# A change to a kernel

A Trainium2 kernel in Tile. Each change is traced through the code before it is run; then its result is given, and at the end why.

## The inputs

From the reference program:

~~~python
D_MODEL = 1024
BATCH = 1
SEQ = 1024
DEPTH = 1
N_HEADS = 8
HEAD_DIM = 64
V_DIM = 2 * HEAD_DIM
ATTN_QK = N_HEADS * 2 * HEAD_DIM
ATTN_V = N_HEADS * V_DIM
Q_BLOCK = 128
POOL_WINDOWS = (2, 4, 8, 16)
N_POOL_GROUPS = len(POOL_WINDOWS)
POOL_GROUP_IN = 128
POOL_IN = N_POOL_GROUPS * POOL_GROUP_IN
POOL_GROUP_OUT = D_MODEL // N_POOL_GROUPS
N_BRANCHES = 2
IN_COLS = 2 * ATTN_QK + ATTN_V + POOL_IN + N_BRANCHES * D_MODEL
D_FF = -(-8 * D_MODEL // (3 * 256)) * 256
ALPHA = (2 * DEPTH) ** 0.25
BETA = (8 * DEPTH) ** -0.25
LN_EPS = 1e-5
RMS_EPS = 1e-5
N_MOD = 6
kernel_name = "hybrid_diffattn_multipool_deepnorm_block"
_first_inputs = setup_inputs
_drawn_inputs = setup_inputs
def setup_inputs(seed: int = 0) -> dict:
    key = jax.random.key(seed)
    ks = jax.random.split(key, 20)
    n = jax.random.normal
    f32 = jnp.float32
    L, D = DEPTH, D_MODEL
    return {
        "x": n(ks[0], (BATCH, SEQ, D), f32),
        "c": n(ks[1], (BATCH, D), f32),
        "w_ada": n(ks[2], (L, D, N_MOD * D), f32) * (0.5 * D ** -0.5),
        "b_ada": n(ks[3], (L, N_MOD * D), f32) * 0.01,
        "w_in": n(ks[4], (L, D, IN_COLS), f32) * D ** -0.5,
        "lambda_q1": n(ks[5], (L, HEAD_DIM), f32) * 0.1,
        "lambda_k1": n(ks[6], (L, HEAD_DIM), f32) * 0.1,
        "lambda_q2": n(ks[7], (L, HEAD_DIM), f32) * 0.1,
        "lambda_k2": n(ks[8], (L, HEAD_DIM), f32) * 0.1,
        "sub_g": 1.0 + 0.02 * n(ks[9], (L, V_DIM), f32),
        "w_pool": n(ks[10], (L, N_POOL_GROUPS, POOL_GROUP_IN, POOL_GROUP_OUT), f32) * POOL_GROUP_IN ** -0.5,
        "pool_scale": 1.0 + 0.1 * n(ks[11], (L, D), f32),
        "w_out": n(ks[12], (L, D, D), f32) * (BETA * D ** -0.5),
        "ln1_g": 1.0 + 0.02 * n(ks[13], (L, D), f32),
        "ln1_b": 0.02 * n(ks[14], (L, D), f32),
        "w_ffn_in": n(ks[15], (L, D, 2 * D_FF), f32) * D ** -0.5,
        "w_ffn_out": n(ks[16], (L, D_FF, D), f32) * (BETA * D_FF ** -0.5),
        "ln2_g": 1.0 + 0.02 * n(ks[17], (L, D), f32),
        "ln2_b": 0.02 * n(ks[18], (L, D), f32),
    }
def setup_inputs(seed=0):
    import zlib
    import numpy as np
    out = dict(_first_inputs(seed))
    spreads = {}
    factors = {'b_ada': 8.0,
     'lambda_q1': 200.0,
     'lambda_k1': 8.0,
     'lambda_q2': 8.0,
     'lambda_k2': 8.0,
     'sub_g': 46.866,
     'pool_scale': 24.286,
     'ln1_g': 21.752,
     'ln1_b': 21.79,
     'ln2_g': 24.916,
     'ln2_b': 24.381,
     'w_ffn_in': 4.001,
     'w_ffn_out': 3.888}
    for name, (base, spread) in spreads.items():
        noise = np.random.default_rng([zlib.crc32(name.encode()), seed]).standard_normal(out[name].shape)
        drawn = base * np.exp(spread * noise) if base else spread * noise
        out[name] = __import__('jax').numpy.asarray(drawn.astype(out[name].dtype))
    for name, factor in factors.items():
        out[name] = (out[name] * factor).astype(out[name].dtype)
    return out
def setup_inputs(seed=0):
    import zlib
    import numpy as np
    out = dict(_drawn_inputs(seed))
    spreads = {}
    factors = {'sub_g': 2.883, 'ln1_b': 2.696, 'ln2_g': 2.98, 'ln2_b': 2.963}
    for name, (base, spread) in spreads.items():
        noise = np.random.default_rng([zlib.crc32(name.encode()), seed]).standard_normal(out[name].shape)
        drawn = base * np.exp(spread * noise) if base else spread * noise
        out[name] = __import__('jax').numpy.asarray(drawn.astype(out[name].dtype))
    for name, factor in factors.items():
        out[name] = (out[name] * factor).astype(out[name].dtype)
    return out
~~~

## The kernel

This version passes the check below. Parts that the changes do not touch are left out, as marked.

~~~python
import math
from contextlib import ExitStack
import concourse.bass as bass
import concourse.tile as tile
from concourse import mybir
from concourse.masks import make_identity
from concourse._compat import with_exitstack
F32 = mybir.dt.float32
F32R = mybir.dt.float32r
F16 = mybir.dt.float16
I32 = mybir.dt.int32
AF = mybir.ActivationFunctionType
ALU = mybir.AluOpType
PSUM = bass.MemoryType.PSUM
DRAM = bass.MemoryType.DRAM
P = 128
S = 1024
D = 1024
KT = D // P
NH = 8
DH = 64
DFF = 2816
NF = DFF // P
HF = 512
ALPHA = 2.0 ** 0.25
EPS = 1e-5
LAMBDA_INIT = 0.8 - 0.6 * math.exp(0.0)
OSH = 2.0 ** -44
LAM_MAX = 1e26
# ... lines 30 to 36 left out
):
# ... lines 38 to 42 left out
    wfi = w_ffn_in[0]
    wfo = w_ffn_out[0]
    wo = w_out[0]
    const = ctx.enter_context(tc.tile_pool(name="const", bufs=1))
    small = ctx.enter_context(tc.tile_pool(name="small", bufs=3))
    big = ctx.enter_context(tc.tile_pool(name="big", bufs=1, reuse_waits="tile"))
    wp = ctx.enter_context(tc.tile_pool(name="wp", bufs=2, reuse_waits="tile"))
    pp = ctx.enter_context(tc.tile_pool(name="pp", bufs=1, space=PSUM))
    dram = ctx.enter_context(tc.tile_pool(name="dram", bufs=1, space=DRAM))
    def ps_s(nm):
        return pp.tile([P, 1024], F32, tag="s", bufs=2, name=nm)
    def ps_g(nm):
        return pp.tile([P, HF], F32, tag="x", bufs=4, name=nm)
    def ps_tr(nm):
        return pp.tile([P, 4, P], F32, tag="x", bufs=4, name=nm)
    ps_av = ps_g
    mixD = dram.tile([2, D, S], F32, tag="mixD", name="mixD")
    poolD = dram.tile([D, S], F32, tag="poolD", name="poolD")
    x1D = dram.tile([S, D], F32, tag="x1D", name="x1D")
    woD = dram.tile([D, D], F32, tag="woD", name="woD")
    midD = dram.tile([2, NF, P, HF], F32, tag="midD", name="midD")
    wfD = dram.tile([7, NF // 2, P, 2, HF], F32, tag="wfD", name="wfD")
    ident = const.tile([P, P], F32, name="ident")
    make_identity(nc, ident)
    ones = const.tile([P, P], F32, name="ones")
    nc.vector.memset(ones, 1.0)
    table = const.tile([P, 1920], F16, name="table")
    cols = const.tile([P, 57], F32, name="cols")
    cact = const.tile([P, KT], F32, name="cact")
    modc = const.tile([P, 48], F32, name="modc")
    psc = const.tile([P, KT], F32, name="psc")
    subc = const.tile([P, 1], F32, name="subc")
    nlam = const.tile([P, 1], F32, name="nlam")
    mhalf = const.tile([P, 4], F32, name="mhalf")
    nc.gpsimd.memset(mhalf, -0.5)
    def rsqrt(y, v, n, nm):
        nc.gpsimd.tensor_tensor(y, v, mhalf[:, 0:n], op=ALU.pow)
    def split(hi, lo, src, eng=None):
        nc.scalar.copy(hi, src)
        (eng or nc.vector).tensor_tensor(lo, src, hi.bitcast(F32), op=ALU.subtract)
    def mm3(ps, lh, ll, rh, rl, start, stop, skip=False):
        nc.tensor.matmul(ps, lh, rh, start=start, stop=False, skip_group_check=skip)
        nc.tensor.matmul(ps, lh, rl, start=False, stop=False, skip_group_check=skip)
        nc.tensor.matmul(ps, ll, rh, start=False, stop=stop, skip_group_check=skip)
    def load_raw(src, nm):
        raw = wp.tile([P, KT, P], F32, tag="raw", bufs=3, name=nm)
        nc.sync.dma_start(raw, src)
        return raw
    def wprep(src, nm, pool=None, pre="w", bufs=2, eng=None):
        raw = load_raw(src, nm + "_r")
        pool = pool or wp
        hi = pool.tile([P, KT, P], F32R, tag=pre + "hi", bufs=bufs, name=nm + "_h")
        lo = pool.tile([P, KT, P], F32R, tag=pre + "lo", bufs=bufs, name=nm + "_l")
        split(hi, lo, raw, eng)
        return hi, lo
    def wcols(w, c0):
        return w[:, c0:c0 + P].rearrange("(k p) c -> p k c", p=P)
    hT_h = big.tile([P, KT, S], F32R, tag="A", name="hT_h")
    hT_l = big.tile([P, KT, S], F32R, tag="B", name="hT_l")
    def proj(w, hf, nm):
        ps = ps_g(nm)
        hi, lo = w
        for k in range(KT):
            mm3(ps, hi[:, k, :], lo[:, k, :],
                hT_h[:, k, hf * HF:(hf + 1) * HF], hT_l[:, k, hf * HF:(hf + 1) * HF],
                k == 0, k == KT - 1)
        return ps
    def ln_stats(src, mv, nm):
        st = small.tile([P, 2, 6], F32, tag="bst", name=nm)
        for i in range(2):
            nc.vector.bn_stats(st[:, i, :], src[:, i * HF:(i + 1) * HF])
        nc.vector.bn_aggr(mv, st)
    def rstd_of(mv, n, nm):
        v = small.tile([P, n], F32, tag="rv%d" % n, name=nm + "_v")
        y = small.tile([P, n], F32, tag="ry%d" % n, bufs=4, name=nm + "_y")
        nc.gpsimd.tensor_scalar(v, mv, EPS, None, op0=ALU.add)
        rsqrt(y, v, n, nm)
        return y
    def norm(dst, src, nm):
        m = small.tile([P, 2], F32, tag="nmv", name=nm + "mv")
        ln_stats(src, m, nm + "st")
        r = rstd_of(m[:, 1:2], 1, nm + "rs")
        nc.vector.tensor_scalar(dst, src, m[:, 0:1], r, op0=ALU.subtract, op1=ALU.mult)
    def norm_affine(z, g, b, nm):
        m = small.tile([P, 2], F32, tag="nmv", name=nm + "mv")
        ln_stats(z, m, nm + "st")
        r = rstd_of(m[:, 1:2], 1, nm + "rs")
        nc.vector.scalar_tensor_tensor(z, z, m[:, 0:1], g, op0=ALU.subtract, op1=ALU.mult)
        nc.vector.scalar_tensor_tensor(z, z, r, b, op0=ALU.mult, op1=ALU.add)
    def finish(t, z, g, b):
        norm_affine(z, g, b, "n1_%d" % t)
        nc.sync.dma_start(x1D[t * P:(t + 1) * P, :], z)
    acc_tiles = {}
    def ada_step(j, k, pool):
        raw = wp.tile([P, D], F32, tag="raw", bufs=3, name="ada_%d_%d" % (j, k))
        nc.sync.dma_start(raw, wada[k * P:(k + 1) * P, j * D:(j + 1) * D])
        if k == 0:
            acc_tiles[j] = pool.tile([P, D], F32, tag="acc", bufs=1, name="acc%d" % j)
            nc.vector.tensor_scalar(acc_tiles[j], raw, cact[:, 0:1], None, op0=ALU.mult)
        else:
            nc.vector.scalar_tensor_tensor(acc_tiles[j], raw, cact[:, k:k + 1], acc_tiles[j],
                                           op0=ALU.mult, op1=ALU.add)
    def ada_fin(j):
        ps = ps_av("adaps%d" % j)
        for k in range(KT):
            nc.tensor.matmul(ps[:, k:k + 1], acc_tiles[j][:, k * P:(k + 1) * P], ones[:, 0:1],
                             start=True, stop=True)
        nc.vector.tensor_tensor(modc[:, j * KT:(j + 1) * KT], ps[:, 0:KT],
                                cols[:, j * KT:(j + 1) * KT], op=ALU.add)
        if j == 4:
            nc.vector.tensor_scalar(modc[:, j * KT:(j + 1) * KT], modc[:, j * KT:(j + 1) * KT],
                                    1.0, None, op0=ALU.add)
    def bcast_cols(ps, colv, n):
        for i in range(n):
            nc.tensor.matmul(ps[:, i * P:(i + 1) * P], colv[:, i:i + 1].to_broadcast((P, P)), ident,
                             start=True, stop=True, is_transpose=True)
    def bcast_row2(dst, j, banks):
        for i in range(2):
            bcast_cols(banks[i], modc[:, j * KT + 4 * i:j * KT + 4 * i + 4], 4)
            nc.scalar.copy(dst[:, i * HF:(i + 1) * HF], banks[i])
    def bcast_row(dst, j):
        for i in range(2):
            ps = ps_g("bps%d_%d" % (j, i))
            bcast_cols(ps, modc[:, j * KT + 4 * i:j * KT + 4 * i + 4], 4)
            nc.scalar.copy(dst[:, i * HF:(i + 1) * HF], ps)
    batch = [("u", 3, 3072 + 3 * P), ("u", 2, 3072 + 2 * P), ("q", 0, 0)]
    wb = {}
    with tc.tile_pool(name="pre", bufs=1, reuse_waits="tile") as pre:
        stage = pre.tile([P, P], F32, name="stage")
        stc = pre.tile([KT, P], F32, name="stc")
# ... lines 173 to 177 left out
        def ada_load(g):
            for nm, c0 in (("sc", D), ("sh", 0)):
                raw = pre.tile([P, KT, 256], F32, tag="x", bufs=6, name="r%s%d" % (nm, g))
                nc.sync.dma_start(raw, wada[:, c0 + g * 256:c0 + (g + 1) * 256].rearrange("(k p) c -> p k c", p=P))
                ada[nm, g] = raw
        xt = []
        for i in range(4):
            t = pre.tile([P, 2, D], F32, tag="x", bufs=6, name="x%d" % i)
# ... lines 186 to 191 left out
        ctanh = pre.tile([P, KT], F32, name="ctanh")
# ... lines 193 to 195 left out
        nT = pre.tile([P, KT, S], F32, name="nT")
        mv = [pre.tile([P, 2, 2], F32, tag="mv", bufs=4, name="mv%d" % b) for b in range(4)]
        rs = {}
        def x_stats(b):
            for i in range(2):
                ln_stats(xt[2 * b + i], mv[b][:, i, :], "xs%d" % (2 * b + i))
            rs[b] = rstd_of(mv[b][:, :, 1], 2, "rsx%d" % b)
        def x_norm(b):
            for i in range(2):
                ti = 2 * b + i
                nc.vector.tensor_scalar(xt[ti], xt[ti], mv[b][:, i, 0:1], rs[b][:, i:i + 1],
                                        op0=ALU.subtract, op1=ALU.mult)
                ps = ps_s("xtr%d" % ti).rearrange("p (a b) -> p a b", b=P)
                for k in range(KT):
                    nc.tensor.matmul(ps[:, k, :], xt[ti][:, k * P:(k + 1) * P], ident,
                                     start=True, stop=True, is_transpose=True)
                nc.scalar.copy(nT[:, :, ti * P:(ti + 1) * P], ps)
        accs, rows, psms = {}, {}, {}
        def ada_gemv(g, nms=("sc", "sh")):
            for nm in nms:
                accs[nm, g] = pre.tile([P, 256], F32, tag="a" + nm, bufs=2, name="a%s%d" % (nm, g))
            for kk in range(KT):
                for nm in nms:
                    raw, a = ada[nm, g], accs[nm, g]
                    if kk == 0:
                        nc.vector.tensor_scalar(a, raw[:, 0, :], cact[:, 0:1], None, op0=ALU.mult)
                    else:
                        nc.vector.scalar_tensor_tensor(a, raw[:, kk, :], cact[:, kk:kk + 1], a,
                                                       op0=ALU.mult, op1=ALU.add)
        def ada_gemv_pe(g, nm):
            ps = ps_g("gps%d" % g)
            for k in range(KT):
                nc.tensor.matmul(ps[0:1, 0:256], cact[:, k:k + 1], ada[nm, g][:, k, :],
                                 start=k == 0, stop=k == KT - 1)
            rows[nm, g] = pre.tile([1, 256], F32, tag="row", bufs=2, name="row%d" % g)
            nc.scalar.copy(rows[nm, g], ps[0:1, 0:256])
        def ada_cols(g, nms=("sc", "sh")):
            if g not in psms:
                psms[g] = ps_g("psm%d" % g)
            for nm in nms:
                for q in range(2):
                    o = psms[g][:, 2 * (nm == "sh") + q:2 * (nm == "sh") + q + 1]
                    qs = slice(q * P, (q + 1) * P)
                    if (nm, g) in rows:
                        nc.tensor.matmul(o, rows[nm, g][:, qs], ident[0:1, 0:1],
                                         start=True, stop=True, is_transpose=True)
                    else:
                        nc.tensor.matmul(o, accs[nm, g][:, qs], ones[:, 0:1], start=True, stop=True)
        def ada_h(g):
            psm = psms[g]
            ks = slice(2 * g, 2 * g + 2)
            kt_ = slice(KT + 2 * g, KT + 2 * g + 2)
            nc.vector.scalar_tensor_tensor(modc[:, kt_], psm[:, 0:2], 1.0, cols[:, kt_], op0=ALU.add, op1=ALU.add)
            nc.vector.tensor_tensor(modc[:, ks], psm[:, 2:4], cols[:, ks], op=ALU.add)
        def h_tile(k, eng=None):
            hfp = pre.tile([P, S], F32, tag="hf", bufs=2, name="hf%d" % k)
            nc.scalar.activation(hfp, nT[:, k, :], AF.Identity, bias=modc[:, k:k + 1],
                                 scale=modc[:, KT + k:KT + k + 1])
            split(hT_h[:, k, :], hT_l[:, k, :], hfp, eng)
        pb = {("u", 3): ps_s("pbu3"), ("u", 2): ps_s("pbu2")}
        pq = []
        def batch_mm(g0, n0=0, n1=6, step=1):
            if not pq:
                pq.extend((ps_g("pbq0"), ps_g("pbq1")))
            for k, (nm, g, _) in [(k, b) for k in (2 * g0, 2 * g0 + 1) for b in batch][n0:n1:step]:
                for hf in range(2):
                    cs = slice(hf * HF, (hf + 1) * HF)
                    ps = pq[hf] if nm == "q" else pb[nm, g][:, cs]
                    mm3(ps, wb[nm, g][0][:, k, :], wb[nm, g][1][:, k, :],
                        hT_h[:, k, cs], hT_l[:, k, cs], k == 0, k == KT - 1)
        def new_w(tag, nm, pool=wp, bufs=2):
            return pool.tile([P, KT, P], F32R, tag=tag, bufs=bufs, name=nm)
        def batch_w(n, raw):
            nm, gg, _ = batch[n]
            wb[nm, gg] = tuple(new_w(tg, "wb%d%s" % (n, tg), *((wp, 2) if n < 2 else (pre, 1))) for tg in ("whi", "wlo"))
            nc.scalar.copy(wb[nm, gg][0], raw)
        def batch_lo(n, raw):
            hi, lo = wb[batch[n][0:2]]
            nc.gpsimd.tensor_tensor(lo, raw, hi.bitcast(F32), op=ALU.subtract)
        def distances(i):
            it = pre.tile([P, 960], I32, tag="hf", bufs=2, name="it%d" % i)
            tf = pre.tile([P, 960], F32, tag="hf", bufs=2, name="tf%d" % i)
            nc.gpsimd.iota(it, pattern=[[-1, 960]], base=896 - 960 * i, channel_multiplier=1)
            nc.gpsimd.tensor_copy(tf, it)
            return tf
        def distances_end(i, tf):
            nc.vector.scalar_tensor_tensor(table[:, i * 960:(i + 1) * 960], tf, -1.0, tf,
                                           op0=ALU.mult, op1=ALU.min)
# ... lines 284 to 347 left out
        lamv = pre.tile([P, 4, DH], F32, name="lamv")
# ... lines 349 to 353 left out
        lp = pre.tile([P, 2, DH], F32, name="lp")
        l4 = lamv.rearrange("p (a b) d -> p a b d", b=2)
        nc.vector.tensor_tensor(lp, l4[:, :, 0, :], l4[:, :, 1, :], op=ALU.mult)
        le = pre.tile([P, 2], F32, name="le")
# ... lines 358 to 364 left out
    def stats_of(src, nm):
        st = small.tile([P, 2, 6], F32, tag="bst", name=nm + "st")
        for i in range(2):
            nc.vector.bn_stats(st[:, i, :], src[:, i * HF:(i + 1) * HF])
        return stats_end(st, nm)
    def stats_end(st, nm):
        m = small.tile([P, 2], F32, tag="smv", bufs=8, name=nm + "mv")
        r = small.tile([P, 1], F32, tag="srs", bufs=8, name=nm + "rs")
        nc.vector.bn_aggr(m, st)
        nc.gpsimd.tensor_scalar(r, m[:, 1:2], EPS, None, op0=ALU.add)
        rsqrt(r, r, 1, nm)
        return m, r
    def affine(z, st, g, b):
        m, r = st
        nc.vector.scalar_tensor_tensor(z, z, m[:, 0:1], g, op0=ALU.subtract, op1=ALU.mult)
        nc.vector.scalar_tensor_tensor(z, z, r, b, op0=ALU.mult, op1=ALU.add)
    tcol = lambda t: slice((t % 4) * P, (t % 4 + 1) * P)
    def turn(t, n2):
        pt = []
        if t == 7:
            p8 = ps_s("m2_7t")
            pt = [p8[:, k * P:(k + 1) * P] for k in range(KT)]
        else:
            for q in range(2):
                p4 = ps_tr("m2_%dt%d" % (t, q))
                pt += [p4[:, i, :] for i in range(4)]
        for k in range(KT):
            nc.tensor.matmul(pt[k], n2[:, k * P:(k + 1) * P], ident, start=True, stop=True, is_transpose=True)
        return pt
    def modulate(dst, pt):
        for k in range(KT):
            nc.scalar.activation(dst[:, k, :], pt[k], AF.Identity,
                                 bias=modc[:, 24 + k:25 + k], scale=modc[:, 32 + k:33 + k])
    def S2(t):
        s2_[t] = stats_of(zs[t], "m2_%d" % t)
    def N(t):
        n2_[t] = zs[t] if t < 4 else cp.tile([P, D], F32, tag="n2", bufs=2, name="m2_%dn" % t)
        m, r = s2_[t]
        nc.vector.tensor_scalar(n2_[t], zs[t], m[:, 0:1], r, op0=ALU.subtract, op1=ALU.mult)
    def T(t):
        pt_[t] = turn(t, n2_[t])
    def M(t):
        hf_[t] = hr[:, :, tcol(t)] if t > 3 else zs[t].rearrange("p (a b) -> p a b", b=P)
        modulate(hf_[t], pt_[t])
    with ExitStack() as ctx2:
        at1 = ctx2.enter_context(tc.tile_pool(name="at1", bufs=1, reuse_waits="tile"))
        kd, qd, vt, gate = {}, {}, {}, {}
        def evac_q(h, hf, ps):
            sc = 2.0 ** (h - 2)
            for m in range(2):
                r = slice(m * DH, (m + 1) * DH)
                o = slice((1 - m) * DH, (2 - m) * DH)
                t = at1.tile([P, 2, HF], F32R, tag="qd%d" % m, bufs=3, name="q%d_%d_%d" % (h, hf, m))
                nc.scalar.mul(t[r, 0, :], ps[r, :], sc)
                nc.vector.scalar_tensor_tensor(t[r, 1, :], ps[r, :], sc, t[r, 0, :].bitcast(F32),
                                               op0=ALU.mult, op1=ALU.subtract)
                nc.sync.dma_start(t[o].bitcast(F32), t[r].bitcast(F32))
                qd[h, hf, m] = t
        def evac_k(h, hf, ps):
            cs = slice(hf * HF, (hf + 1) * HF)
            for m in range(2):
                if hf == 0:
                    kd[h, m] = at1.tile([P, S], F32R, tag="kd%d" % m, bufs=2, name="k%d_%d" % (h, m))
                t = kd[h, m]
                r = slice(m * DH, (m + 1) * DH)
                o = slice((1 - m) * DH, (2 - m) * DH)
                nc.scalar.copy(t[r, cs], ps[r, :])
                nc.vector.tensor_tensor(t[o, cs], ps[r, :], t[r, cs].bitcast(F32), op=ALU.subtract)
        def evac_v(h, hf, ps):
            if hf == 0:
                vt[h] = (at1.tile([P, KT, P], F32R, tag="vh", name="vh%d" % h),
                         at1.tile([P, KT, P], F32R, tag="vl", name="vl%d" % h))
            vT = at1.tile([P, HF], F32, tag="vT", name="vT%d_%d" % (h, hf))
            nc.scalar.copy(vT, ps)
            pt = ps_g("vtr%d_%d" % (h, hf))
            for i in range(4):
                nc.tensor.matmul(pt[:, i * P:(i + 1) * P], vT[:, i * P:(i + 1) * P], ident,
                                 start=True, stop=True, is_transpose=True)
            ks = slice(4 * hf, 4 * hf + 4)
            split(vt[h][0][:, ks, :], vt[h][1][:, ks, :], pt.rearrange("p (a b) -> p a b", b=P))
        pool_on_right = tc.tile_pool(name="pl", bufs=1, side="right", reuse_waits="tile")
        with pool_on_right as pl:
            u, pc = {}, {}
            def u_evac(g, srcs):
                u[g] = pl.tile([P, S + 16], F32, tag="u", bufs=3, name="u%d" % g)
                nc.vector.memset(u[g][:, 0:8], 0.0)
                nc.vector.memset(u[g][:, S + 8:S + 16], 0.0)
                for hf in range(2):
                    nc.scalar.copy(u[g][:, 8 + hf * HF:8 + (hf + 1) * HF], srcs[hf])
            def window(g):
                hw = 1 << g
                ug = u[g]
                cur = pl.tile([P, S + 16], F32, tag="wa", name="wa%d" % g)
# ... lines 458 to 460 left out
                for lev in range(g):
                    nxt = pl.tile([P, S + 16], F32, tag="wb" if lev % 2 == 0 else "wa", name="w%d_%d" % (g, lev))
# ... lines 463 to 468 left out
                ed = small.tile([P, 16], F32, tag="ed", bufs=2, name="ed%d" % g)
# ... lines 470 to 477 left out
                ph = pl.tile([P, S], F32R, tag="ph", name="ph%d" % g)
                pll = pl.tile([P, S], F32R, tag="pl", name="pl%d" % g)
# ... lines 480 to 482 left out
            def wpool(g):
                wr = pl.tile([P, 256], F32, tag="wr", name="wr%d" % g)
                nc.sync.dma_start(wr, w_pool[0, g])
                wh = pl.tile([P, 256], F32R, tag="wh", name="wph%d" % g)
                wl = pl.tile([P, 256], F32R, tag="wl", name="wpl%d" % g)
                split(wh, wl, wr)
                wpl[g] = (wh, wl)
            def pool_mm(g):
                wh, wl = wpl[g]
                ph, pll = pc[g]
                for m in range(2):
                    mi = 2 * g + m
                    for hf in range(2):
# ... lines 496 to 499 left out
                        po_ = pl.tile([P, HF], F32, tag="po", bufs=3, name="po%d_%d" % (mi, hf))
# ... lines 501 to 527 left out
        at = ctx2.enter_context(tc.tile_pool(name="at2", bufs=1, reuse_waits="tile"))
        def evac_gate(which, h, hf, ps):
            if hf == 0:
                gate[which, h] = at.tile([P, S], F32, tag="gate%s" % which, name="g%s%d" % (which, h))
            nc.scalar.activation(gate[which, h][:, hf * HF:(hf + 1) * HF], ps, AF.Tanh, scale=0.5)
        def scores(h, j, zt):
# ... lines 534 to 536 left out
            for m in range(2):
# ... lines 538 to 545 left out
                t = at.tile([P, S], F32, tag="s%d" % m, bufs=2, name="e%d_%d_%d" % (h, j, m))
                nm = small.tile([P, 1], F32, tag="nm", bufs=6, name="nm%d_%d_%d" % (h, j, m))
# ... lines 548 to 552 left out
            c1 = small.tile([P, 1], F32, tag="c1", bufs=4, name="c1_%d_%d" % (h, j))
# ... lines 554 to 557 left out
        def transposes(h, j, a, aT):
            js = slice((j % 2) * P, (j % 2 + 1) * P)
            for q in range(2):
                pt = ps_tr("at%d_%d_%d" % (h, j, q))
                for i in range(4):
                    kt = 4 * q + i
                    nc.tensor.matmul(pt[:, i, :], a[:, kt * P:(kt + 1) * P], ident,
                                     start=True, stop=True, is_transpose=True)
                split(aT[0][:, 4 * q:4 * q + 4, js], aT[1][:, 4 * q:4 * q + 4, js], pt)
        def av(h, g, aT, o_sb, sq):
            ps = ps_av("av%d_%d" % (h, g))
            vh, vl = vt[h]
            for k in range(KT):
                mm3(ps[:, 0:256], vh[:, k, :], vl[:, k, :], aT[0][:, k, :], aT[1][:, k, :],
                    k == 0, k == KT - 1)
            gs = slice((g % 2) * 256, (g % 2 + 1) * 256)
            nc.scalar.copy(o_sb[:, gs], ps[:, 0:256])
            nc.scalar.activation(sq[:, gs], ps[:, 0:256], AF.Square, scale=OSH)
        def rms(h, hf, sq, zt):
# ... lines 577 to 581 left out
            ms = small.tile([P, 4], F32, tag="ms", name=nm + "s")
            nc.scalar.copy(ms, ps[:, 0:4])
            zz = small.tile([P, 4], F32, tag="zz", name=nm + "z")
            v = small.tile([P, 4], F32, tag="zv", name=nm + "v")
            mk = small.tile([P, 4], F32, tag="zm", name=nm + "m")
            f = small.tile([P, 4], F32, tag="zf", name=nm + "f")
# ... lines 588 to 599 left out
        def mix(h, hf, o_sb, f):
            cs = slice(hf * HF, (hf + 1) * HF)
            nm = "mx%d_%d" % (h, hf)
            pt = at.tile([P, HF], F32, tag="pt", bufs=1, name=nm + "p")
# ... lines 604 to 610 left out
            if h == NH - 1 and hf == 1:
                mh = at.tile([P, KT, 256], F32R, tag="aTh", name=nm + "h")
                mh = mh.rearrange("p a b -> p (a b)")[:, 0:S].rearrange("p (a b) -> p a b", a=2)
            else:
                mh = at.tile([P, 2, HF], F32R, tag="mh", name=nm + "h")
# ... lines 616 to 623 left out
        def prep(key, c0):
            if key[1] < NH and key not in wts:
                wts[key] = wprep(wcols(win, c0), "w%s%d" % key)
        def run(key, hf, ev):
            if key[1] < NH:
                ev(key[1], hf, proj(wts[key], hf, "p%s%d_%d" % (key + (hf,))))
# ... lines 630 to 632 left out
        def wo_scale(k):
            if k == 0:
                ypart["g1r"] = at.tile([P, D], F32, tag="acc", name="g1r")
                bcast_row(ypart["g1r"], 2)
            ks = slice(k * P, (k + 1) * P)
            raw = wp.tile([P, D], F32, tag="raw", bufs=3, name="wos%d" % k)
            nc.sync.dma_start(raw, wo[ks, :])
            nc.gpsimd.tensor_tensor(raw, raw, ypart["g1r"], op=ALU.mult)
            nc.sync.dma_start(woD[ks, :], raw)
        def wo_prep(k):
            if k == 0:
                ypart["w"] = (big.tile([P, KT, D], F32R, tag="A", name="wo_h"),
                              big.tile([P, KT, D], F32R, tag="B", name="wo_l"))
            raw = wp.tile([P, D], F32, tag="raw", bufs=3, name="wor%d" % k)
            nc.sync.dma_start(raw, woD[k * P:(k + 1) * P, :])
            split(ypart["w"][0][:, k, :], ypart["w"][1][:, k, :], raw, nc.gpsimd)
        def out_load(t, mt):
            ts_ = slice(t * P, (t + 1) * P)
            nk = KT - 1 if t < 6 else KT
            for a in range(2):
                nc.sync.dma_start(mt[a][:, 0:nk, :].bitcast(F32),
                                  mixD[a, 0:nk * P, ts_].rearrange("(k p) s -> p k s", p=P))
        def out_mm(t, mt, ps=None, hfs=(0, 1)):
            ps = ps_s("y%d" % t) if ps is None else ps
            mt = [[m[:, k, :] for k in range(KT)] for m in mt]
            if t < 6:
                for a in range(2):
                    mt[a][KT - 1] = ypart["mh" if t < 4 else "mh1"][:, a, t % 4 * P:(t % 4 + 1) * P]
            for hf in hfs:
                cs = slice(hf * HF, (hf + 1) * HF)
                for k in range(KT):
                    mm3(ps[:, cs], mt[0][k], mt[1][k],
                        ypart["w"][0][:, k, cs], ypart["w"][1][:, k, cs], k == 0, k == KT - 1)
            return ps
        def out_res(t, ps, z, xr=None):
            if xr is None:
                xr = wp.tile([P, D], F32, tag="raw", bufs=3, name="xr%d" % t)
            nc.sync.dma_start(xr, x2[t * P:(t + 1) * P, :])
            nc.vector.scalar_tensor_tensor(z, xr, ALPHA, ps, op0=ALU.mult, op1=ALU.add)
        def ln_rows():
            t = at.tile([P, 2, D], F32, tag="aTl", name="ln1r")
            nc.sync.dma_start(t[:, 0, :], ln1_g[0:1, :].to_broadcast((P, D)))
            nc.sync.dma_start(t[:, 1, :], ln1_b[0:1, :].to_broadcast((P, D)))
            ypart["ln1"] = (t[:, 0, :], t[:, 1, :])
        mts = {}
        def early_load(t):
            pool, tags, n = {0: (at1, ("kd0", "kd1"), 2), 1: (at1, ("qd0", "qd1"), 3), 4: (at1, ("vh", "vl"), 1),
                             5: (at, ("gatea", "gatep"), 1)}.get(t, (at, ("s0", "s1"), 2))
            mt = [pool.tile([P, KT, P], F32R, tag=tags[a], bufs=n, name="mt%d_%d" % (t, a)) for a in range(2)]
            mts[t] = mt
            out_load(t, mt)
        def early(t):
            ps = out_mm(t, mts[t])
            zs[t] = wp.tile([P, D], F32, tag="whi" if t % 2 == 0 else "wlo", bufs=2, name="z%d" % t)
            out_res(t, ps, zs[t])
        state = {}
        pend_av = []
        def rms_mix(h, hf, part):
            if h < 0:
                return
            o_sb, sq, zt = state[h, hf]
            if part == 0:
                state[h, hf, "f"] = rms(h, hf, sq, zt)
            else:
                mix(h, hf, o_sb, state[h, hf, "f"])
        for h in range(NH):
            if h == 0:
                zt = small.tile([P, 2, 8], F32, tag="zt", bufs=2, name="zt0")
# ... lines 701 to 744 left out
            for j in range(8):
                hf = j // 4
                if j % 4 == 0:
                    o_sb = at.tile([P, HF], F32, tag="o", bufs=2, name="o%d_%d" % (h, hf))
                    sq = at.tile([P, HF], F32, tag="sq", bufs=2, name="sq%d_%d" % (h, hf))
# ... lines 750 to 755 left out
                if j == 7 and not last:
                    zt = small.tile([P, 2, 8], F32, tag="zt", bufs=2, name="zt%d" % n)
# ... lines 758 to 767 left out
                if j % 2 == 0:
                    aT = (at.tile([P, KT, 256], F32R, tag="aTh", name="ah%d_%d" % (h, j)),
                          at.tile([P, KT, 256], F32R, tag="aTl", name="al%d_%d" % (h, j)))
# ... lines 771 to 778 left out
    ffp = hp.enter_context(tc.tile_pool(name="ffp", bufs=1, reuse_waits="tile"))
    h0h = ffp.tile([P, KT, HF], F32R, name="h0h")
    h0l = ffp.tile([P, KT, HF], F32R, name="h0l")
    zxs = ExitStack()
    zxp = zxs.enter_context(tc.tile_pool(name="zx", bufs=1, reuse_waits="tile"))
    zx = zxp.tile([P, 4, D], F32, name="zx")
    evp = hp.enter_context(tc.tile_pool(name="ev", bufs=1, side="right", reuse_waits="tile"))
    hrs = ExitStack()
    hrp = hrs.enter_context(tc.tile_pool(name="hr", bufs=1, side="right", reuse_waits="tile"))
    hr = hrp.tile([P, KT, HF], F32, name="hr")
    b11 = (h0h[:, 0:4, :], h0l[:, 0:4, :])
    b21 = (h0h[:, 4:8, :], h0l[:, 4:8, :])
    BR = 4
    chain = {}
    def prod(ps, w, x, start, stop):
        for k in range(4):
            mm3(ps, w[0][:, k, :], w[1][:, k, :], x[0][:, k, :], x[1][:, k, :],
                start and k == 0, stop and k == 3, True)
    def first_w(f, rawg, eng=None):
        w = (wp.tile([P, KT, P], F32R, tag="whi", bufs=2, name="wg%d_h" % f),
             wp.tile([P, KT, P], F32R, tag="wlo", bufs=2, name="wg%d_l" % f))
        split(*w, rawg, eng)
        return w
    def first_mm(f, w):
        a = ps_g("fa%d" % f)
        bc = ps_s("fb%d" % f)
        prod(a, [o[:, 0:4, :] for o in w], b11, True, False)
        prod(bc[:, 0:HF], [o[:, 4:8, :] for o in w], b21, True, True)
        chain[f] = (a, None, bc)
    def first_cp(f):
        a, _, bc = chain[f]
        p1 = evp.tile([P, HF], F32, tag="c11", bufs=4, name="p1_%d" % f)
        nc.scalar.copy(p1, a)
        chain[f] = (a, p1, bc)
    def first_add(f, keep):
        a, p1, bc = chain[f]
        nc.vector.tensor_tensor(p1, p1, bc[:, 0:HF], op=ALU.add)
        if not keep:
            chain[f] = (a, p1, None)
# ... lines 818 to 820 left out
    cp = cps.enter_context(tc.tile_pool(name="cp", bufs=1, reuse_waits="tile"))
    l1g = cp.tile([P, D], F32, name="l1g")
    l1b = cp.tile([P, D], F32, name="l1b")
# ... lines 824 to 826 left out
    for t in (6, 7):
        mt[t] = [cp.tile([P, KT, P], F32R, tag="mt%d" % a, bufs=2, name="mt%d_%d" % (t, a)) for a in range(2)]
        out_load(t, mt[t])
    xr = wp.tile([P, D], F32, tag="raw", bufs=3, name="xr4")
# ... lines 831 to 834 left out
    def rest_w(f, rawg, rawu, step):
        r11, r12, r21, r22 = rawg[:, 0:4, :], rawg[:, 4:8, :], rawu[:, 0:4, :], rawu[:, 4:8, :]
        if step == 0:
            ops_[f] = []
            ops_[f, "s"] = [evp.tile([P, 4, P], F32, tag="st", bufs=2, name="ws%d_%d" % (f, i)) for i in range(2)]
        def op_split(src):
            n = len(ops_[f])
            o = (fp.tile([P, 4, P], F32R, tag="oh", bufs=4, name="oh%d_%d" % (f, n)),
                 fp.tile([P, 4, P], F32R, tag="ol", bufs=4, name="ol%d_%d" % (f, n)))
            split(*o, src)
            ops_[f].append(o)
# ... lines 846 to 875 left out
        else:
            split(*cut(t4, t), f4_[t])
    f4_ = {}
    def R(t):
        out_res(t, y_[t], zs[t], xr)
    def S1(t):
        s1_[t] = stats_of(zs[t], "n1_%d" % t)
    def A(t):
        affine(zs[t], s1_[t], l1g, l1b)
        nc.sync.dma_start(x1D[t * P:(t + 1) * P, :], zs[t])
    def H(t, eng=None):
        split(h0h[:, :, tcol(t)], h0l[:, :, tcol(t)], hf_[t], eng)
    def X(t):
        js = tcol(t)
        x12, x22 = hr[:, 0:4, js], hr[:, 4:8, js]
        vec(x12, x12, b11[0][:, :, js].bitcast(F32), op=ALU.subtract)
        vec(x12, x12, b11[1][:, :, js].bitcast(F32), op=ALU.subtract)
    def big_ops():
        oA = big.tile([P, 4, 4, HF], F32R, tag="A", name="oA")
        oB = big.tile([P, 4, 4, HF], F32R, tag="B", name="oB")
        return (oA[:, 0], oA[:, 1]), (oA[:, 2], oA[:, 3]), (oB[:, 0], oB[:, 1]), (oB[:, 2], oB[:, 3])
    cut = lambda o, t: (o[0][:, :, tcol(t)], o[1][:, :, tcol(t)])
    tt2 = {}
    def B22h(t):
        nc.scalar.copy(cut(b22, t)[0], hr[:, 4:8, tcol(t)])
    def B22l(t):
        o = cut(b22, t)
        pol(o[1], hr[:, 4:8, tcol(t)], o[0].bitcast(F32), op=ALU.subtract)
    def X2(t):
        x12, x22 = hr[:, 0:4, tcol(t)], hr[:, 4:8, tcol(t)]
        tt2[t] = x22 if t < 7 else th_tile("t2s").rearrange("p (a b) -> p a b", b=P)
        vec(tt2[t], x22, x12, op=ALU.subtract)
    def X2h(t):
        nc.scalar.copy(cut(t2, t)[0], tt2[t])
    def X2l(t):
        o = cut(t2, t)
        vec(o[1], tt2[t], o[0].bitcast(F32), op=ALU.subtract)
    def rest_a(f):
        a, c11, bc = chain[f]
        c = (ps_s("fc%d" % f) if bc is None else bc)[:, HF:]
        prod(a, ops_[f][0], t2, False, False)
        u2 = ev_tile("u2_%d" % f)
        nc.scalar.copy(u2, a)
        prod(c, ops_[f][1], t1, True, False)
        p5 = ev_tile("p5_%d" % f)
        nc.scalar.copy(p5, c)
        chain[f] = a, c, c11, u2, p5
    def rest_b(f):
        a, c, c11, u2, p5 = chain.pop(f)
        ops = ops_.pop(f)
        prod(a, ops[2], t3, False, False)
        vec(p5, p5, a, op=ALU.add)
        prod(c, ops[3], b22, False, True)
        vec(u2, u2, c, op=ALU.add)
        prod(a, ops[4], t4, False, True)
        for half, (g, u) in enumerate(((c11, a), (u2, p5))):
            th = th_tile("th%d_%d" % (f, half))
            nc.scalar.activation(th, g, AF.Tanh, scale=0.5)
            nc.vector.scalar_tensor_tensor(th, th, 1.0, g, op0=ALU.add, op1=ALU.mult)
            nc.vector.scalar_tensor_tensor(th, th, 0.5, u, op0=ALU.mult, op1=ALU.mult)
            (nc.gpsimd if f == NF - 1 else nc.sync).dma_start(midD[half, f], th)
    with tc.manual_schedule(engines={nc.vector.engine, nc.gpsimd.engine, nc.tensor.engine, nc.scalar.engine}):
        H(0); H(1)
        R(4); S1(4); S2(3); A(4); N(3); S2(4); N(4)
        T(3); M(3)
        y_[6] = out_mm(6, mt[6], None, (0,))
        R(5); S1(5); H(2); A(5); S2(5); N(5); H(3)
        T(4); M(4)
        w_[0] = first_w(0, gload(0), nc.gpsimd)
        out_mm(6, mt[6], y_[6], (1,))
        T(5); M(5)
        R(6); S1(6); X(4); A(6); S2(6); X(5); N(6)
        w_[1] = first_w(1, gload(1), nc.gpsimd)
        y_[7] = out_mm(7, mt[7])
        t2, t3, t4, b22 = big_ops()
        T(6)
        B22h(4); B22h(5); M(6); B22l(4)
        R(7); S1(7); X2(4); X2h(4); B22h(6); B22l(5); B22l(6)
        first_mm(0, w_[0])
        first_cp(0)
        A(7); S2(7); X2(5); X2l(4)
        w_[2] = first_w(2, gload(2), nc.gpsimd)
        first_mm(1, w_[1])
        first_cp(1)
        X2h(5)
        N(7); first_add(0, False); T(7)
        w_[3] = first_w(3, gload(3), nc.gpsimd)
        M(7)
        cps.close()
        zxs.close()
        o1 = hp.enter_context(tc.tile_pool(name="o1", bufs=1, reuse_waits="tile")).tile([P, KT, HF], F32R, name="o1")
        t1 = (o1[:, 0:4, :], o1[:, 4:8, :])
        fp = hp.enter_context(tc.tile_pool(name="fp", bufs=1, reuse_waits="tile"))
        ev_tile = lambda nm: fp.tile([P, HF], F32, tag="ev", bufs=4, name=nm)
        th_tile = lambda nm: fp.tile([P, HF], F32, tag="th", bufs=4, name=nm)
        X(6); X2(6); X2l(5); X2h(6); X3(4, 0); X3(5, 0); X3(6, 0); X2l(6); first_add(1, False)
        rg0, ru0 = gload(0), uload(0)
        rest_w(0, rg0, ru0, 0)
        B22h(7); B22l(7)
        X3(4, 1); X3(5, 1)
        X(7); X2(7); X2h(7)
        rest_w(0, rg0, ru0, 1)
        X2l(7)
        rest_w(0, rg0, ru0, 2)
        X3(6, 1)
        first_mm(2, w_[2])
        first_cp(2)
        for t in range(4, 8):
            split(*cut(t1, t), hr[:, 0:4, tcol(t)])
        first_add(2, False)
        X3(7, 1)
        first_mm(3, w_[3])
        X3(4, 2); X3(5, 2); X3(6, 2); X3(7, 2)
        rest_w(0, rg0, ru0, 3)
        X3(7, 0)
        X3(4, 3); X3(5, 3); X3(6, 3); X3(7, 3)
        first_cp(3)
        rest_a(0)
        first_add(3, False)
        rest_w(0, rg0, ru0, 4)
        X3(4, 4); X3(5, 4); X3(6, 4); X3(7, 4)
        rest_w(0, rg0, ru0, 5)
    NK = NF // 2
    RING = ("whi", "wlo", "raw", "whi", "wlo", "raw", "raw")
    nring = [0]
    def fw_load(q, k):
        tag = RING[nring[0] % len(RING)]
        nring[0] += 1
        w = wp.tile([P, 2, HF], F32R, tag=tag, bufs=3 if tag == "raw" else 2, name="w%d_%d" % (q, k))
        nc.sync.dma_start(w.bitcast(F32), wfD[q - 1, k])
        return w
    def first_out():
        ws = [fw_load(2, k) for k in range(2)]
        m = wp.tile([P, 2, HF], F32, tag="raw", bufs=3, name="raw_m")
        nring[0] += 1
        nc.sync.dma_start(m, midD[0, NK:NK + 2].rearrange("f p c -> p f c"))
        ops = []
        for k in range(2):
            mo = [fp.tile([P, 4, P], F32R, tag=tag, bufs=4, name="m_%s%d" % (tag, k)).rearrange("p a b -> p (a b)")
                  for tag in ("oh", "ol")]
            split(mo[0], mo[1], m[:, k, :])
            ops.append((mo, ws[k]))
        return ops
    def fw_prep():
        def op(q, k, src):
            w = fwp.tile([P, 2, HF], F32R, tag="fwo", bufs=2, name="fw%d_%d" % (q, k))
            split(w[:, 0, :], w[:, 1, :], src)
            nc.sync.dma_start(wfD[q - 1, k], w.bitcast(F32))
        for k in range(NK):
            w11, w12, w21, w22 = [fwp.tile([P, HF], F32, tag="fw%d%d" % ij, bufs=1, name="fw%d%d_%d" % (*ij, k))
                                  for ij in ((0, 0), (0, 1), (1, 0), (1, 1))]
            for w, i, j in ((w11, 0, 0), (w12, 0, 1), (w21, 1, 0), (w22, 1, 1)):
                nc.sync.dma_start(w, wfo[(i * NK + k) * P:(i * NK + k + 1) * P, j * HF:(j + 1) * HF])
            yield
            op(2, k, w21)
            pol(w12, w12, w11, op=ALU.subtract)
            yield
            op(3, k, w22)
            pol(w22, w22, w12, op=ALU.subtract)
            yield
            op(1, k, w11)
            pol(w11, w22, w11, op=ALU.subtract)
            yield
            op(5, k, w12)
            pol(w21, w21, w22, op=ALU.subtract)
            yield
            op(6, k, w22)
            yield
            op(7, k, w11)
            yield
            op(4, k, w21)
            yield
    for f in range(NF):
        if f > 0:
            rawg, rawu = gload(f), uload(f)
        if f >= BR:
            first_mm(f, first_w(f, rawg))
            first_cp(f)
            first_add(f, True)
        if f > 0:
            for step in range(6):
                rest_w(f, rawg, rawu, step)
            rest_a(f)
        if f == NF - 1:
            out_ops = first_out()
        rest_b(f)
        if f == 0:
            hrs.close()
            fwp = hp.enter_context(tc.tile_pool(name="fwp", bufs=1, side="right", reuse_waits="tile"))
            prep = fw_prep()
        else:
            for _ in range(8 * NK * f // (NF - 2) - 8 * NK * (f - 1) // (NF - 2)):
                next(prep, None)
    hp.close()
    mA = big.tile([P, 16, HF], F32, tag="A", name="mA")
    mB = big.tile([P, 16, HF], F32, tag="B", name="mB")
    with tc.tile_pool(name="fo", bufs=1, reuse_waits="tile") as fo:
        m12 = fo.tile([P, NK, HF], F32, name="m12")
        m11, m21 = mA[:, 0:NK, :], mB[:, 0:NK, :]
        opt = lambda tag, nm: fo.tile([P, HF], F32R, tag=tag, bufs=4, name=nm)
        zlo = fo.tile([P, 4, D], F32, name="zlo")
        e3 = fo.tile([P, 4, HF], F32, name="e3")
        m22 = fo.tile([P, NK, HF], F32, name="m22")
        flat = lambda x: x.rearrange("p a b -> p (a b)")
        g2r, l2g = flat(mA[:, 11:13, :]), flat(mA[:, 13:15, :])
        l2b, xr = flat(mB[:, 11:13, :]), flat(mB[:, 13:15, :])
        zhi = m12[:, 0:8, :].rearrange("p (a b) c -> p a (b c)", b=2)
        lo_, hi_ = slice(0, HF), slice(HF, D)
        a = [ps_g("oa%d" % t) for t in range(4)]
        b = []
        for t in range(2):
            s_ = ps_s("ob%d" % t)
            b += [s_[:, 0:HF], s_[:, HF:]]
        ops, src = {(2, k): out_ops[k] for k in range(2)}, {}
        ws = {}
        def loads(q, k):
            ws[q, k] = fw_load(q, k)
        def sums(q, k):
            if k % 2:
                return
            n = min(2, NK - k)
            m11_, m12_, m21_, m22_ = [m[:, k:k + n, :] for m in (m11, m12, m21, m22)]
            if q == 2:
                r = m12_
            elif q == 1:
                r = m11_
            elif q == 5:
                pol(m21_, m21_, m22_, op=ALU.add)
                r = m21_
            elif q == 6:
                pol(m11_, m21_, m11_, op=ALU.subtract)
                r = m11_
            elif q == 3:
                pol(m12_, m12_, m11_, op=ALU.subtract)
                r = m12_
            elif q == 7:
                pol(m11_, m22_, m11_, op=ALU.subtract)
                r = m11_
            else:
                r = m22_
            for i in range(n):
                src[q, k + i] = r[:, i, :]
        def splits(q, k):
            nm = "%d_%d" % (q, k)
            m = opt("moh", "moh" + nm), opt("mol", "mol" + nm)
            split(m[0], m[1], src[q, k])
            ops[q, k] = (m, ws[q, k])
        def x1load(t, cs, xr):
            nc.sync.dma_start(xr, x1D[t * P:(t + 1) * P, cs])
            return xr
        def residual(z, c, cs, xr):
            vec(z, c, g2r[:, cs], op=ALU.mult)
            nc.vector.scalar_tensor_tensor(z, xr, ALPHA, z, op0=ALU.mult, op1=ALU.add)
        def shift(st):
            m, r = st
            nm = small.tile([P, 1], F32, tag="snm", bufs=4, name="nmr")
            pol(nm, m[:, 0:1], r, op=ALU.mult)
            nc.gpsimd.tensor_scalar(nm, nm, -1.0, None, op0=ALU.mult)
            return m, r, nm
        def norm_act(z, st):
            nc.scalar.activation(z, z, AF.Identity, bias=st[2], scale=st[1])
        def gain_pool(z, cs):
            pol(z, z, l2g[:, cs], op=ALU.mult)
            pol(z, z, l2b[:, cs], op=ALU.add)
        def zl(t):
            residual(zlo[:, t, lo_], zlo[:, t, lo_], lo_, x1load(t, lo_, xr[:, t % 2 * HF:t % 2 * HF + HF]))
        def zr(t):
            residual(zlo[:, t, hi_], zlo[:, t, hi_], hi_, x1load(t, hi_, xr[:, t % 2 * HF:t % 2 * HF + HF]))
            st_[t] = shift(stats_of(zlo[:, t, :], "n2_%d" % t))
        def zn(t):
            norm_act(zlo[:, t, :], st_[t])
        def zo(t):
            gain_pool(zlo[:, t, :], slice(0, D))
            nc.sync.dma_start(out2[t * P:(t + 1) * P, :], zlo[:, t, :])
        bst = {}
        def c22(t):
            z = zhi[:, t, hi_]
            residual(z, z, hi_, m11[:, 4 + t, :])
            bst[t] = e3[:, t, 0:12].rearrange("p (a b) -> p a b", b=6)
            nc.vector.bn_stats(bst[t][:, 1, :], z)
        def last_stats(t):
            z = zhi[:, t, lo_]
            residual(z, a[t], lo_, m11[:, t, :])
            nc.vector.bn_stats(bst[t][:, 0, :], z)
        def last_norm(t):
            st_[4 + t] = stats_end(bst[t], "n2_%d" % (4 + t))
            if t < 3:
                st_[4 + t] = shift(st_[4 + t])
        def last_half(t, cs, ap):
            z = zhi[:, t, cs]
            if ap:
                norm_act(z, st_[4 + t])
                gain_pool(z, cs)
            else:
                affine(z, st_[4 + t][0:2], l2g[:, cs], l2b[:, cs])
            (nc.scalar if cs is hi_ else nc.sync).dma_start(out2[(4 + t) * P:(5 + t) * P, cs], z)
        st_ = {}
        def chunk(dst, half, k0, p, e, q):
            q.dma_start(dst[:, p:e, :], midD[half, k0 + p:k0 + e].rearrange("f p c -> p f c"))
        xh = [xr[:, 0:HF], xr[:, HF:]]
        hooks = {}
        def hook(q, k, fn, *args):
            hooks.setdefault((q, k), []).append((fn, args))
        hook(2, 4, bcast_row2, g2r, 5, a[2:4])
        for k, (p, e) in ((1, (0, 4)), (5, (4, NK))):
            hook(1, k, chunk, m21, 1, 0, p, e, nc.gpsimd)
            hook(1, k, chunk, m22, 1, NK, p, e, nc.gpsimd)
        hook(1, 6, nc.sync.dma_start, l2g, ln2_g[0:1, :].to_broadcast((P, D)))
        hook(1, 6, nc.sync.dma_start, l2b, ln2_b[0:1, :].to_broadcast((P, D)))
# ... lines 1185 to 1227 left out
        def go(q, k, t):
            m, w = ops[q, k]
            ts_ = slice(t * P, (t + 1) * P)
            acc = b if q in (2, 5, 3) else a
            mm3(acc[t], m[0][:, ts_], m[1][:, ts_], w[:, 0, :], w[:, 1, :],
                q in first_ and k == 0, q in final and k == NK - 1, True)
        steps = [(q, k) for q in (2, 1, 5, 6, 3, 7, 4) for k in range(NK)]
        with tc.manual_schedule(engines={nc.sync.engine, nc.scalar.engine, nc.vector.engine, nc.tensor.engine,
                                         nc.gpsimd.engine}):
            for p, e in ((2, 6), (6, NK - 1), (0, 2)):
                chunk(m12, 0, NK, p, e, nc.sync)
            chunk(m12, 0, NK, NK - 1, NK, nc.gpsimd)
            for p, e in ((0, 4), (4, NK)):
                chunk(m11, 0, 0, p, e, nc.gpsimd)
            for i in range(-6, len(steps)):
# ... lines 1243 to 1245 left out
                for fn, ahead in ((loads, 6), (sums, 4), (splits, 3)):
                    if 2 <= i + ahead < len(steps):
                        if fn is not sums and n and k == NK - 1:
                            behind.append((fn, steps[i + ahead]))
                        else:
                            fn(*steps[i + ahead])
                if i < 0:
                    continue
                if k < NK - n:
                    for t in range(4):
                        go(q, k, t)
                for fn, args in hooks.get((q, k), ()):
                    fn(*args)
                if k == NK - 1:
                    for t in range(4):
                        for kk in range(NK - n, NK):
                            go(q, kk, t)
                        evac(q, t)
                    for fn, step in behind:
                        fn(*step)
_INS = ['x', 'c', 'w_ada', 'b_ada', 'w_in', 'lambda_q1', 'lambda_k1', 'lambda_q2', 'lambda_k2', 'sub_g',
        'w_pool', 'pool_scale', 'w_out', 'ln1_g', 'ln1_b', 'w_ffn_in', 'w_ffn_out', 'ln2_g', 'ln2_b']
_OUTS = [((1, 1024, 1024), 'float32')]
def kernel(**inputs):
# ... lines 1270 to 1276 left out
    for name in _INS:
        a = _np.ascontiguousarray(inputs[name])
        arrays[f"in_{name}_dram"] = a
        args.append(nc.dram_tensor(f"in_{name}_dram", a.shape, _mybir.dt.from_np(a.dtype), kind="ExternalInput").ap())
    for i, (shape, dtype) in enumerate(_OUTS):
        dt = _mybir.dt.from_np(_np.dtype(dtype))
        args.append(nc.dram_tensor(f"out_{i}_dram", shape, dt, kind="ExternalOutput").ap())
# ... lines 1284 to 1289 left out
~~~

## The check

Each version is built for the chip and then run in the instruction-level simulator with its race detector on. The run must end, and the outputs must be finite and agree with the reference within bounds. A version can fail by a data race, a semaphore race, a deadlock, NaN or inf, wrong values, a read of memory that it has not written, or a refusal by the build. The simulator fills memory that was never written with NaN and refuses most reads of bytes that still belong to an earlier tile. Tile gives a tile its slot at its first write; tiles of one tag take their slots in the order in which the code first writes them, while other ready work may be reordered; a deadlock over slots is found when the kernel is built. The race detector takes semaphore waits and drains, with what follows from them, as order. Queue order serves between TensorE's matmuls and transposes, except in the row-tile case below; on another engine it does not order a compute instruction's write after an earlier compute instruction's read, whatever the distance. It also counts as data races, when nothing orders them, two engines on one PSUM bank and 32-partition quadrant, reads included; two matmuls from different row tiles of one tiling mode into one bank and quadrant; and two Pool instructions in which different Q7 cores both read or both write the same 16 partitions, the cores being counted from each operand's start partition. A wait on an engine's compute instruction covers its earlier compute instructions. Most reads of SBUF or PSUM bytes last written under another tensor's name are refused, padding included.

## Change 1, to the kernel above

~~~diff
--- before.py
+++ after.py
@@ -1018,14 +1018,14 @@
         return ops
     def fw_prep():
         def op(q, k, src):
-            w = fwp.tile([P, 2, HF], F32R, tag="fwo", bufs=2, name="fw%d_%d" % (q, k))
+            w = fwp.tile([P, 2, HF], F32R, tag="fwo", bufs=4, name="fw%d_%d" % (q, k))
             split(w[:, 0, :], w[:, 1, :], src)
-            nc.sync.dma_start(wfD[q - 1, k], w.bitcast(F32))
+            nc.scalar.dma_start(wfD[q - 1, k], w.bitcast(F32))
         for k in range(NK):
             w11, w12, w21, w22 = [fwp.tile([P, HF], F32, tag="fw%d%d" % ij, bufs=1, name="fw%d%d_%d" % (*ij, k))
                                   for ij in ((0, 0), (0, 1), (1, 0), (1, 1))]
             for w, i, j in ((w11, 0, 0), (w12, 0, 1), (w21, 1, 0), (w22, 1, 1)):
-                nc.sync.dma_start(w, wfo[(i * NK + k) * P:(i * NK + k + 1) * P, j * HF:(j + 1) * HF])
+                nc.scalar.dma_start(w, wfo[(i * NK + k) * P:(i * NK + k + 1) * P, j * HF:(j + 1) * HF])
             yield
             op(2, k, w21)
             pol(w12, w12, w11, op=ALU.subtract)
~~~

### Trace

1. The diff, in order.
 - `fw_prep.op`: tag `fwo` of pool `fwp` goes from `bufs=2` to `bufs=4`; tile shape `[P, 2, HF]` F32R is unchanged.
 - `op`'s store to `wfD[q - 1, k]` moves from the sync queue to the scalar queue.
 - The four loads of `wfo` quarters into `fw00`, `fw01`, `fw10`, `fw11` move to the scalar queue. No PSUM, index or shape changes.

2. Queue legality. Is a DMA from ScalarE allowed here? The Trainium skill's DMA page puts SP and ACT both on the hardware descriptor path, where a cast is not permitted. The loads are F32 to F32. The store reads `w.bitcast(F32)` into F32 `wfD`, so no cast appears. Rows are 128 partitions with contiguous runs, far below the descriptor limit. The move is legal.

3. Ordering of the store. Does `wfD[q - 1, k]` still reach `fw_load` in order? For q=2, k=0, `split` writes both halves of `w`, the scalar DMA reads them, and `fw_load(2, 0)` later reads `wfD[1, 0]` from sync. `wfD` is a Tile DRAM tile, so its write-then-read dependency becomes a semaphore wait whichever queue issues the store. Queue order was not what held it.

4. Could the scalar queue form a cycle? At k=1 the load of `w11` needs the slot of tag `fw00` (`bufs=1`), whose last reader is `op(7, 0, w11)`: a ScalarE copy and a subtract, both coded earlier. The load of `w21` waits for `op(4, 0, w21)`, also earlier. The store waits for the vector subtract in `split`, which needs only `src` and the copy before it. Each of these waits points back in code order, from k=0 through k=10; ScalarE may stall, but none of these edges returns forward.

5. Slots of `fwo`. With seven operands per k, uses run 2, 3, 1, 5, 6, 7, 4; at four slots the fifth use (q=6) waits for the store of q=2, coded earlier. Rotation is sound. The remaining question is bytes.

6. Size of `fwp`. One `fwo` tile is 2*512*4 = 4096 bytes per partition. Before: 2*4096 + 4*2048 = 16384, precisely the size of `hr` (8*512*4 = 16384), which `hrs.close()` releases on the right side just before `fwp` opens. After: 4*4096 + 4*2048 = 24576. The pool no longer fits in the place of `hr`; is there 8192 bytes elsewhere?

7. Pools live when `fwp` opens, bytes per partition:
 - `big`: tags A and B, 32768 each = 65536.
 - `wp`: `raw` 3*4096, `whi` 2*4096, `wlo` 2*4096 = 28672.
 - `ffp`: `h0h`, `h0l` = 32768.
 - `o1`: 16384.
 - `fp`: `ev`, `th`, `oh`, `ol`, each 4*2048 = 32768.
 - `evp`: `c11` 4*2048 plus `st` 2*2048 = 12288.
 These sum to 188416. `const` printed tiles, padded to 32 bytes: 512+512+3840+256+32+192+32+32+32+32 = 5472. `small` printed tags come to about 2400. Without `fwp` the total is about 196290.

8. Against the limit. The SBUF page gives trn2 224 KiB active less 16 KiB of descriptor scratch, about 208 KiB = 212992. Before: 196290 + 16384 = about 212670, which fits by a few hundred bytes. After: 196290 + 24576 = about 220870, over by about 7.7 KiB. Uncertainty in `small` is hundreds of bytes and cannot recover that; unseen tags would only add.

9. Could something be freed first? `cps.close()` and `zxs.close()` released `cp` and `zx`, but their 32768 + 16384 bytes were re-used by `fp` and `o1`, the same 49152. `ffp`, `o1`, `fp` and `evp` live on `hp`, closed only after the `for f in range(NF)` loop; `rest_a` and `rest_b` use `t1`, `ops_` and `c11` until f=21. The earlier phase, with `zx`, `cp` and `hr`, fills the same total, which corroborates the limit. Nothing is free.

10. Weighing. The queue moves close under Tile's tracked dependencies and the legality of ACT DMAs. The added two `fwo` slots need 8192 bytes where about 300 remain. Pool space is settled while building, so that comes before any simulated instruction and on every schedule. The forecast is a build refusal for lack of SBUF space.

Verdict before the run: the build refuses it (chance of passing: 4 in 100).

### Result

The version was refused by the build.

~~~text
ValueError: Not enough space for pool "fwp" with 24 kb per partition, max_allocated=0 in MemoryType.SB. There was 16.125 kb per partition left
  Pool allocated at kernel.py:1064
  line 1285, in kernel: encoder_block_kernel(tc, *args)
~~~

## Trying a fix

Steps 6 and 8 of the trace found this: pool "fwp" asks 24 kb, four `fwo` slots plus four quarter tiles, against 16.125 kb left. `bufs=4` set it off. Three slots need 20 kb; only two fit, while the queue moves are no fault.

~~~diff
--- before.py
+++ after.py
@@ -1019,5 +1019,5 @@
     def fw_prep():
         def op(q, k, src):
-            w = fwp.tile([P, 2, HF], F32R, tag="fwo", bufs=4, name="fw%d_%d" % (q, k))
+            w = fwp.tile([P, 2, HF], F32R, tag="fwo", bufs=2, name="fw%d_%d" % (q, k))
             split(w[:, 0, :], w[:, 1, :], src)
             nc.scalar.dma_start(wfD[q - 1, k], w.bitcast(F32))
~~~

With two `fwo` slots the pool takes 8 + 8 = 16 kb, which fits 16.125 kb. The loads and stores stay on the scalar queue. The new risk is a slot cycle there: the third operand's ScalarE copy waits for the first operand's store, now on the same engine. That store is coded earlier and for its data waits only for its own copy and subtract, so no cycle shows. Tile still orders `wfD` by semaphores. Chance of passing: 92 in 100.

The patched version passed the check.

The run confirms that two `fwo` slots let the pool fit and that the four loads and seven stores of each `k` pass the check from the scalar queue; the patched version was not run on a chip. The patch cures the fault. It gives up the deeper `fwo` ring, so the third operand again waits for the first one's store, and it keeps both queue moves. No other printed place needs mending.

## Why change 1 failed

The deciding rule is that a pool must fit in the space left per partition when it is opened. The message gives that space, and the code gives the sizes. Before the change `fwp` had exactly the size of `hr`, whose pool `hrs.close()` releases on the same side just before; the pools on `hp` stay open until after the loop.

On a chip. The build refuses this version, so no program exists and nothing reaches a chip.

The trace in hindsight. Step 6 decided it, and steps 7 to 9 confirmed it. Step 8 is slightly off: before the change it says the kernel "fits by a few hundred bytes", and step 10 says "about 300 remain". The message's figure is 16512 bytes, so 128 remain after the old 16384. The "over by about 7.7 KiB" of step 8 is really 8064 bytes, 7.875 KiB. The `small` total in step 7 was an estimate, since some of its tags may stand in left-out lines. The patched version settles the doubts of steps 2 to 4 for two slots: the store and loads on the scalar queue neither raced nor deadlocked in the simulator. Four `fwo` slots with enough space were not run.

To carry over. When `bufs` of a tag is raised in a pool that takes over the place of a closed one, compare the new pool's bytes per partition with what the closed pool freed plus the slack that remains.
